# A change to a kernel

A Trainium2 kernel in raw Bass. Each change is traced through the code before it is run; then its result is given, and at the end why.

## The inputs

From the reference program:

~~~python
D_MODEL = 1024
BATCH = 1
SEQ = 256
DEPTH = 2
GRID_W = 64
CTX_LEN = 256
N_MIXERS = 2
N_MAMBA = (DEPTH + 1) // 2
N_HYENA = DEPTH // 2
DEEPNORM_ALPHA = (2 * DEPTH) ** 0.25
DEEPNORM_BETA = (8 * DEPTH) ** -0.25
LN_EPS = 1e-5
RMS_EPS = 1e-5
SSM_INNER = 2 * D_MODEL
SSM_HEAD_DIM = 64
SSM_HEADS = SSM_INNER // SSM_HEAD_DIM
SSM_GROUPS = 4
SSM_STATE = 128
SSM_CHUNK = 128
SSM_CONV = 3
SSM_CONV_DIM = SSM_INNER + 2 * SSM_GROUPS * SSM_STATE
SSM_IN_DIM = SSM_INNER + SSM_CONV_DIM + 2 * SSM_HEADS
HYENA_ORDER = 2
HYENA_SHORT = 3
HYENA_EMB = 33
HYENA_FF = 64
HYENA_INNER_MLPS = 2
HYENA_STEEP_DECAY = 0.3
HYENA_GENTLE_DECAY = 1.5
HYENA_TARGET = 1e-2
HYENA_NORM_EPS = 1e-6
PEER_HEADS = 8
PEER_NKEYS = 128
PEER_EXPERTS = PEER_NKEYS * PEER_NKEYS
PEER_DK = 256
PEER_TOPK = 16
PEER_BLOCK = 128
kernel_name = 'hybrid_ssd_hyena_peer_dit'
~~~

The reference program's inputs, by name, type and shape:

~~~text
x: float32 [1, 256, 1024]
c: float32 [1, 1024]
ctx: float32 [1, 256, 1024]
c_ctx: float32 [1024]
ada_w: float32 [2, 1024, 6144]
ada_b: float32 [2, 6144]
ln_g: float32 [2, 2, 1024]
ln_b: float32 [2, 2, 1024]
m_w_in: float32 [1, 1024, 5184]
m_conv_w: float32 [1, 3, 3, 3072]
m_conv_b: float32 [1, 3072]
m_a_log: float32 [1, 2, 32]
m_dt_bias: float32 [1, 2, 32]
m_d: float32 [1, 32]
m_norm_w: float32 [1, 2048]
m_w_out: float32 [1, 2048, 1024]
h_w_in: float32 [1, 1024, 3072]
h_conv_w: float32 [1, 3, 3072]
h_conv_b: float32 [1, 3072]
h_f_w1: float32 [1, 33, 64]
h_f_b1: float32 [1, 64]
h_f_w2: float32 [1, 2, 64, 64]
h_f_b2: float32 [1, 2, 64]
h_f_w3: float32 [1, 64, 4096]
h_freq: float32 [1, 64]
h_bias: float32 [1, 2, 1024]
h_w_out: float32 [1, 1024, 1024]
p_wq: float32 [2, 1024, 2048]
p_k1: float32 [2, 8, 128, 128]
p_k2: float32 [2, 8, 128, 128]
p_u: float32 [2, 16384, 1024]
p_v: float32 [2, 16384, 1024]
~~~

## The kernel

This version passes the check below. Parts that the changes do not touch are left out, as marked.

~~~python
import math
from contextlib import ExitStack
import concourse.bass as bass
from concourse import mybir
F32 = mybir.dt.float32
F32R = mybir.dt.float32r
U32 = mybir.dt.uint32
ACT = mybir.ActivationFunctionType
ALU = mybir.AluOpType
AX = mybir.AxisListType
P = 128
D = 1024
KD = D // P
T = 256
TT = T // P
GRID_W = 64
ROWS = T // GRID_W
DEPTH = 2
ALPHA = (2 * DEPTH) ** 0.25
EPS = 1e-5
INNER = 2 * D
HEADS = 32
HD = 64
GROUPS = 4
HPG = HEADS // GROUPS
GW = HPG * HD
XBC_CT = (INNER + 2 * GROUPS * P) // P
GATES = (2, 5)
UNITS0 = ((0, 1, 2, 3), tuple(range(4, 12)))
UNITS1 = ((0, 1, 2), tuple(range(3, 12)))
ORDER = 2
HY_EPS = 1e-6
HY_FF = 64
HY_EMB = 33
PH = 8
NK = 128
TOPK = 16
NROW = 2 * PH
BLK = 256
RING = 4
UV = 4
TC = 32
NTC = T // TC
OH = 8
OHR = 4
GI = 4
ROUND = 8
NROUND = (NK - ROUND) // ROUND
PEELED = 2
LOWEST = -3.0e38
V_CW, V_CB, V_NW = 0, 216, 240
V_HCW, V_HCB, V_HB, V_C, V_CC = 256, 328, 352, 368, 376
C_ID, C_LE, C_GE, C_LT, C_GT, C_ONE, C_IOTA = range(7)
H_FR, H_FI, H_BZ, H_C0, H_INV, H_WS, H_WD, H_W1 = 0, 512, 1024, 1280, 1536, 2560, 2688, 2816
H_COLS = 2944
(DC_F0, DC_F1, DC_F2, DC_B1, DC_B0, DC_B3, DC_IF2, DC_IF3, DC_IB2, DC_IB3, DC_TF2, DC_TB3) = range(12)
class BankPlan:
    def __init__(self):
        self.count = [0] * 8
        self.where = {}
    def use(self, key, bank, loop=None):
        assert key not in self.where, key
        self.where[key] = (bank, self.count[bank], 0)
        self.count[bank] += 1
    def loop(self, rounds, uses):
        per = [sum(b == bank for _, b in uses) for bank in range(8)]
        seen = [0] * 8
        for key, bank in uses:
            assert key not in self.where, key
            self.where[key] = (bank, self.count[bank] + seen[bank], per[bank])
            seen[bank] += 1
        for bank in range(8):
            self.count[bank] += rounds * per[bank]
    def __call__(self, key, i=0):
        bank, base, per = self.where[key]
        return bank, base + i * per if per else base
class Chain:
    def __init__(self, sem):
        self.sem, self.n, self.i, self.per = sem, 0, None, 0
    def __call__(self, instruction):
        instruction.then_inc(self.sem, 1)
        self.n += 1
        return self.value()
    def value(self):
        return self.n if self.i is None else self.n + self.i * self.per
    def enter(self, i, per):
        self.i, self.per, self.start = i, per, self.n
    def leave(self, rounds):
        assert self.n - self.start == self.per, (self.n - self.start, self.per)
        self.n = self.start + rounds * self.per
        self.i = None
def build_program(nc, A, out):
    ctx = ExitStack()
    with ctx:
        build_in(nc, A, out, ctx)
def build_in(nc, A, out, ctx):
    sems = {}
    def sem(name):
        if name not in sems:
            sems[name] = ctx.enter_context(nc.semaphore(name))
        return sems[name]
    def sb(scope, name, shape, dt=F32):
        return scope.enter_context(nc.sbuf_tensor(name, shape, dt))
# ... lines 104 to 106 left out
    wring = [sb(ctx, f"weight_block{s}", [P, 2048]) for s in range(RING)]
# ... lines 108 to 116 left out
    ps = [ctx.enter_context(nc.psum_tensor(f"bank{b}", [P, 512], F32)) for b in range(8)]
    ident = cst[:, C_ID, :]
    with ExitStack() as s:
        hT = sb(s, "mixer_input_T", [P, KD, 2 * T])
        bcT = sb(s, "BC_T", [P, 8, T])
        work = sb(s, "conv_work_or_state2", [P, 4096])
        xtok = sb(s, "x_tokens", [P, 4, INNER])
        btok = sb(s, "B_tokens", [P, 4, GROUPS * P])
        dtb = sb(s, "dt_bias_row", [1, 2 * HEADS])
        aneg = sb(s, "a_log_rows", [P, 2 * HEADS])
        dskip = sb(s, "d_skip_rows", [P, HEADS])
        dt_t = sb(s, "dt", [P, 4, 2 * HEADS])
        a_t = sb(s, "a", [P, 4, 2 * HEADS])
        dec = sb(s, "decays", [P, 12, HEADS])
        wst = sb(s, "state_weights", [P, 6, HEADS])
        aM = [sb(s, f"a_masked{j}", [P, HPG, P]) for j in range(2)]
        EM = [sb(s, f"decay_times_cb{j}", [P, HPG, P]) for j in range(2)]
        xw = [sb(s, f"x_weighted{j}", [P, INNER]) for j in range(2)]
        S1 = sb(s, "state_ctx", [P, 2, INNER])
        ss = sb(s, "rms", [P, 24])
    wdt = EM[0][:, 0:4, :].rearrange("p a b -> p (a b)").rearrange("p (k c) -> p k c", k=KD)
    cbm = btok[:, 0, 0:2 * P].rearrange("p (a b) -> p a b", a=2)
    ctxb = xw[0][:, :].rearrange("p (t d) -> p t d", t=TT)
    dtw = S1[:, 0, 0:1536].rearrange("p (n c) -> p n c", n=6)
    zs = [aM[j][:, 0:4, :].rearrange("p a b -> p (a b)") for j in range(2)]
    ubuf = [work[:, j * 1536:j * 1536 + 512] for j in range(2)]
    cacc = [work[:, j * 1536 + 512:j * 1536 + 1024] for j in range(2)]
    xc = [work[:, j * 1536 + 1024:j * 1536 + 1536] for j in range(2)]
    stg = hT[:, 0, 0:3 * P].rearrange("p (a b) -> p a b", a=3)
    fv = xtok[0:HY_FF, 3, 0:8]
    fw1 = xtok[0:HY_EMB, 3, 64:128]
    fw2 = xtok[0:HY_FF, 3, 128:256].rearrange("p (j b) -> p j b", j=2)
    feat = xtok[0:HY_EMB, 3, 256:512]
    hid = xtok[0:HY_FF, 3, 512:1536].rearrange("p (j t) -> p j t", j=4)
# ... lines 151 to 213 left out
    gdram = nc.dram_tensor("g_scratch", [P, NTC, NK * TC], F32).ap()
    hdram = nc.dram_tensor("hidden_scratch", [HY_FF, T], F32).ap()
# ... lines 216 to 220 left out
    def plan_ada(l, units, banks, tbanks):
        before = None
        for u in (*units, None):
            if u is not None:
                plan.use(("ada", l, u), banks[u % 2])
            if before is not None and before // 2 not in GATES:
                plan.use(("adaT", l, before), tbanks[before % 2])
            before = u
# ... lines 229 to 302 left out
    blocks = []
    def columns(w, c0):
        return w[:, c0:c0 + BLK].rearrange("(k p) c -> p k c", p=P)
    def rows(w, r0):
        return w[r0:r0 + 2 * P, :].rearrange("(k p) c -> p k c", p=P)
    first = {}
# ... lines 309 to 311 left out
    def by_count():
        used[0] += 1
        return w_used, used[0]
    def by_bank(key):
        b, n = plan(key)
        return full[b], n + 1
    def stage(name, aps, done):
        first[name] = len(blocks)
        blocks.extend(aps)
        block_done.extend(done(n) for n in range(len(aps)))
    def stage_ada(l, units):
        for u in units:
            stage(("ada", l, u), [columns(A["ada_w"][l], BLK * (2 * u + s)) for s in range(2)],
                  lambda n: by_bank(("ada", l, u)) if n else by_count())
    stage_ada(0, UNITS0[0])
    stage("xbc", [columns(A["m_w_in"][0], INNER + BLK * b) for b in (8, 9, 10, 11, *range(8))], lambda n: by_bank(("xbc", 2 * n + 1)))
    stage_ada(0, UNITS0[1])
    stage("z", [columns(A["m_w_in"][0], BLK * b) for b in range(8)], lambda n: by_bank(("z", n)))
    stage("mout", [rows(A["m_w_out"][0], 2 * P * b) for b in range(8)], lambda n: by_count() if n < 7 else by_bank(("mout", 3)))
    stage_ada(1, UNITS1[0])
    stage(("wq", 0), [columns(A["p_wq"][0], BLK * b) for b in range(8)], lambda n: by_bank(("q", 0, n)))
    stage_ada(1, UNITS1[1])
    stage("hin", [columns(A["h_w_in"][0], BLK * b) for b in range(12)], lambda n: by_bank(("hu", n)))
    stage("hout", [rows(A["h_w_out"][0], 2 * P * b) for b in range(4)], lambda n: by_count() if n < 3 else by_bank(("hout", 3)))
    stage(("wq", 1), [columns(A["p_wq"][1], BLK * b) for b in range(8)], lambda n: by_bank(("q", 1, n)))
    w_loaded = [sem(f"weight_block{s}_loaded") for s in range(RING)]
# ... lines 338 to 342 left out
    def phase_end(eng, n):
        eng.drain().then_inc(phase, 1)
        eng.wait_ge(phase, 5 * n)
    def wait_read(eng, key, i=0):
        b, n = plan(key, i)
        eng.wait_ge(read[b], n + 1)
    def wait_full(eng, key, i=0):
        b, n = plan(key, i)
        eng.wait_ge(full[b], n + 1)
        return b
    def place_free(eng, l, n, i):
        if n >= OHR:
            b, u = plan(("g", l, 2 * (n - OHR) + 1), i)
            eng.wait_ge(full[b], u + 1)
        else:
            b, u = plan(("g", l, 2 * (n + OHR) + 1), i)
            eng.wait_ge(full[b], u - 1)
    def tiles(eng, step):
        for off in range(PEELED):
            step(off, off)
        with eng.Fori(0, NROUND) as i:
            for off in range(PEELED, PEELED + ROUND):
                step(i * ROUND + off, off, i)
        for off in range(ROUND * NROUND + PEELED, NK):
            step(off, off)
    block = ctx.enter_context(nc.Block())
    @block.sync
    def _(sp):
        sp.dma_start(cst[:], A["constants"].rearrange("p (a b) -> p a b", a=7)).then_inc(sem("constants_in"), 16)
        cw = A["m_conv_w"][0].rearrange("i j (c b) -> (i j c) b", b=P)
        loads = [
            (stg[0:128, 0, :], cw[0:128]), (stg[0:88, 1, :], cw[128:216]),
            (stg[88:112, 1, :], A["m_conv_b"][0].rearrange("(c b) -> c b", b=P)),
            (stg[112:128, 1, :], A["m_norm_w"][0].rearrange("(c b) -> c b", b=P)),
            (stg[0:72, 2, :], A["h_conv_w"][0].rearrange("i (c b) -> (i c) b", b=P)),
# ... lines 378 to 389 left out
        ]:
            sp.dma_start(dst, src).then_inc(sem("filter_network_in"), 16)
        def weights(n0, n1):
            for n in range(n0, n1):
                if n >= RING:
                    sp.wait_ge(*block_done[n - RING])
                k = blocks[n].shape[1]
                dst = wring[n % RING][:, :].rearrange("p (k c) -> p k c", k=k)
                sp.dma_start(dst, blocks[n]).then_inc(w_loaded[n % RING], 16)
        def ln_rows(l, j):
            sp.wait_ge(sem("layer_norms_done"), 2 * l + j)
            sp.dma_start(lnb[:, 0, :], A["ln_g"][l, j].partition_broadcast(P)).then_inc(sem("ln_rows_in"), 16)
            sp.dma_start(lnb[:, 1, :], A["ln_b"][l, j].partition_broadcast(P)).then_inc(sem("ln_rows_in"), 16)
        weights(0, 4)
        sp.dma_start(ctxb, A["ctx"].rearrange("o (t p) d -> p (o t) d", p=P)).then_inc(sem("tokens_in"), 16)
        sp.dma_start(xres[:], A["x"].rearrange("o (t p) d -> p (o t) d", p=P)).then_inc(sem("tokens_in"), 16)
        sp.dma_start(wdt, A["m_w_in"][0][:, INNER + XBC_CT * P:].rearrange("(k p) c -> p k c", p=P)).then_inc(sem("dt_in"), 16)
        sp.dma_start(dtb[:], A["m_dt_bias"].rearrange("o a b -> o (a b)")).then_inc(sem("dt_in"), 16)
        sp.dma_start(aneg[:], A["m_a_log"].rearrange("o a b -> (o a b)").partition_broadcast(P)).then_inc(sem("dt_in"), 16)
        sp.dma_start(dskip[:], A["m_d"].rearrange("o b -> (o b)").partition_broadcast(P)).then_inc(sem("dt_in"), 16)
        ln_rows(0, 0)
        sp.wait_ge(sem("sine"), 3)
        sp.dma_start(hdram, hid[:, 0, :]).then_inc(sem("hidden_stored"), 16)
        weights(4, first[("wq", 0)] + 4)
        def peer(l):
            u, v = A["p_u"][l], A["p_v"][l]
            sp.dma_start(kraw[:, 0:PH, :], A["p_k1"][l].rearrange("h k d -> k h d")).then_inc(sem("keys_in"), 16)
            sp.dma_start(kraw[:, PH:, :], A["p_k2"][l].rearrange("h k d -> k h d")).then_inc(sem("keys_in"), 16)
            def tile(m, slot):
                sp.dma_start(uvring[slot][:, 0, :], u[bass.ds(m * P, P), :]).then_inc(uv_loaded[slot], 16)
                sp.dma_start(uvring[slot][:, 1, :], v[bass.ds(m * P, P), :]).then_inc(uv_loaded[slot], 16)
            def g_tiles(n, j):
                sp.dma_start(gt[j][:], gdram[:, :, bass.ds(n * GI * TC, GI * TC)]).then_inc(g_loaded[j], 16)
            weights(first[("wq", l)] + 4, first[("wq", l)] + 8)
            for m in range(UV):
                tile(m, m)
            ln_rows(l, 1)
            if l == 0:
                weights(first[("ada", 1, UNITS1[1][0])], first["hin"] + 4)
            phase_end(sp, 2 + 5 * l)
            phase_end(sp, 3 + 5 * l)
            for j in range(2):
                sp.wait_ge(g_stored[j], 16 + 16 * (l + 1) * (NTC // 2))
            g_tiles(0, 0)
            g_tiles(1, 1)
            def refill(m, slot):
                sp.wait_ge(sem("v_split"), m + (l * NK - UV + 1))
                sp.wait_ge(uv_loaded[slot], 32)
                tile(m, slot)
            with sp.Fori(0, NROUND) as i:
                for off in range(UV, UV + ROUND):
                    refill(i * ROUND + off, off % UV)
                    if off % GI == GI - 1:
                        n = (off + 1) // GI
                        sp.wait_ge(sem("gated"), i * ROUND + (l * NK + (n - 1) * GI))
                        sp.wait_ge(g_loaded[n % 2], 16)
                        g_tiles(i * 2 + n, n % 2)
            for m in range(UV + ROUND * NROUND, NK):
                refill(m, m % UV)
# ... lines 449 to 466 left out
    def _(pe):
        mm = nc.tensor.matmul
        order = {b: 0 for b in range(8)}
        def begin(key, i=0):
            b, n = plan(key, i)
            pe.wait_ge(read[b], n)
            return b
        def block_in(n):
            pe.wait_ge(w_loaded[n % RING], 16 * (n // RING + 1))
            return wring[n % RING]
        pe.wait_ge(sem("constants_in"), 16)
# ... lines 478 to 498 left out
        def modulation_columns(l, u):
            if u // 2 in GATES:
                return
            wait_read(pe, ("ada", l, u))
            b = begin(("adaT", l, u))
            for c in range(4):
                last = nc.tensor.transpose(ps[b][:, 2 * c:2 * c + 2], mrow[u % 2][:, c * P:(c + 1) * P], ident[0:2, 0:2])
            last.then_inc(full[b], 1)
        def modulation(l, units, before=lambda n: None):
            for n, u in enumerate(units):
                before(n)
                modulation_products(l, u)
                if n:
                    modulation_columns(l, units[n - 1])
            modulation_columns(l, units[-1])
        def filter_network(j):
            if j == 3:
                return
            b = begin(("hid", j))
            if j == 0:
                pe.wait_ge(sem("filter_network_in"), 112)
                last = mm(ps[b][0:HY_FF, 0:T], fw1, feat, start=True, stop=True)
            else:
                pe.wait_ge(sem("sine"), j)
                last = mm(ps[b][0:HY_FF, 0:T], fw2[:, j - 1, :], hid[:, 0, :], start=True, stop=True)
            last.then_inc(full[b], 1)
# ... lines 525 to 535 left out
        for k in range(KD):
            wait_read(pe, ("hT", k))
        for t in range(4):
            o = ps[b][:, t * 64:(t + 1) * 64]
            for k in range(KD):
                mm(o, hT[:, k, t * P:(t + 1) * P], wdt[:, k, :], start=(k == 0), stop=False)
            last = mm(o, cst[0:1, C_ONE, :], dtb[0:1, :], start=False, stop=True)
        last.then_inc(full[b], 1)
        for q in range(XBC_CT + 2):
            if q < XBC_CT:
                w = block_in(first["xbc"] + q // 2)
                b = begin(("xbc", q))
                for k in range(KD):
                    last = mm(ps[b][:, :], w[:, k * BLK + (q % 2) * P:k * BLK + (q % 2 + 1) * P], hT[:, k, :],
                              start=(k == 0), stop=(k == KD - 1))
                last.then_inc(full[b], 1)
            r = q - 2
            if 0 <= r < 4 or r >= 8:
                pe.wait_ge(sem("conv_silu"), r + 1)
                b = begin(("xT", r))
                for t in range(4):
                    last = nc.tensor.transpose(ps[b][:, t * P:(t + 1) * P], xc[r % 2][:, t * P:(t + 1) * P], ident)
                last.then_inc(full[b], 1)
        pe.wait_ge(sem("a_ready"), 1)
        b = begin("decay")
        F, B = slice(0, HEADS), slice(HEADS, 2 * HEADS)
# ... lines 562 to 570 left out
        for d in range(2):
            chunks = (0, 1, 2) if d == 0 else (1, 0, 3)
            for n, c in enumerate(chunks):
                j = 3 * d + n
                pe.wait_ge(sem("x_weighted"), j + 1)
                for g in range(GROUPS):
                    if n == 0:
# ... lines 578 to 588 left out
        for c in range(2):
            for g in range(GROUPS):
                ct_ = bcT[:, 4 + g, c * P:(c + 1) * P]
                for d in range(2):
# ... lines 593 to 595 left out
                    st = states[:, d, g * GW:(g + 1) * GW]
                    mm(ps[b][:, :], ct_, st, start=True, stop=True).then_inc(full[b], 1)
                b = begin(("cb", c, g))
                mm(ps[b][:, 0:P], bcT[:, g, c * P:(c + 1) * P], ct_, start=True, stop=True).then_inc(full[b], 1)
                for d in range(2):
                    pe.wait_ge(sem("a_masked"), 2 * (4 * c + g) + d + 1)
                    for h in range(HPG):
                        if h % 4 == 0:
# ... lines 604 to 628 left out
        for j in range(8):
# ... lines 630 to 634 left out
            last.then_inc(full[b], 1)
        def project(name, keys, lhs, kts, ready):
            for k in range(kts):
                ready(k)
# ... lines 639 to 648 left out
        project("mout", [("mout", j) for j in range(4)], lambda k, t: uT[:, k, t * P:(t + 1) * P], 16,
                lambda k: wait_read(pe, ("uT", k // 2)))
        modulation(1, UNITS1[0])
        phase_end(pe, 1)
# ... lines 653 to 669 left out
            def queries(r):
                w = block_in(first[("wq", l)] + r)
                b = begin(("q", l, r))
                for c in range(2):
                    for k in range(KD):
                        last = mm(ps[b][:, c * T:(c + 1) * T], w[:, k * BLK + c * P:k * BLK + (c + 1) * P], tT[:, k, :],
                                  start=(k == 0), stop=(k == KD - 1))
                last.then_inc(full[b], 1)
            def scores(r):
                wait_read(pe, ("q", l, r))
                b = begin(("sc", l, r))
                for t in range(TT):
                    for a in range(2):
                        last = mm(ps[b][:, (2 * t + a) * P:(2 * t + a + 1) * P], qT[r % 2][:, a, t * P:(t + 1) * P], kT[:, PH * a + r, :],
                                  start=True, stop=True)
                last.then_inc(full[b], 1)
# ... lines 686 to 719 left out
            def transpose_u(m, off, h):
                slot = off % UV
                pe.wait_ge(read[4 + h], m + base[4 + h])
                if h == 0:
                    pe.wait_ge(uv_loaded[slot], (m - slot) * 8 + 32 * (l * (NK // UV) + 1))
                for k in range(4):
                    last = nc.tensor.transpose(ps[4 + h][:, k * P:(k + 1) * P], uvring[slot][:, 0, (4 * h + k) * P:(4 * h + k + 1) * P], ident)
                last.then_inc(full[4 + h], 1)
# ... lines 728 to 742 left out
            def step(m, off, i=None):
                if off != NK - 1:
                    transpose_u(m + 1, off + 1, 0)
                j = off % 2
                half_m = (off // 2) if i is None else i * (ROUND // 2) + off // 2
                pe.wait_ge(read[6 + j], half_m + base[6 + j])
                for h in range(2):
                    pe.wait_ge(read[4 + h], m + (base[4 + h] + 1))
                if off == 0:
                    pe.wait_ge(sem("t_split"), l + 1)
                n = 0
                for k in range(KD):
                    for lhs, rhs in ((UThi, tThi), (UThi, tTlo), (UTlo, tThi)):
                        last = mm(ps[6 + j][:, 0:T], lhs[j][:, k, :], rhs[:, k, :], start=(n == 0), stop=(n == 3 * KD - 1))
                        n += 1
                last.then_inc(full[6 + j], 1)
                if off != NK - 1:
                    transpose_u(m + 1, off + 1, 1)
                if off != 0:
                    combine(m - 1, off - 1)
# ... lines 763 to 770 left out
        for t in range(TT):
            for o in range(ORDER):
                for h in range(2):
                    for side in range(2):
                        b = begin(("hflt", n, side))
                        c = o * 2 * D + side * D + h * 512
                        mm(ps[b][:, :], hidden[:, t * P:(t + 1) * P], w3[:, c:c + 512], start=True, stop=True).then_inc(full[b], 1)
                    n += 1
        pe.wait_ge(sem("filter_sides"), 2 * TT * ORDER)
# ... lines 780 to 804 left out
        for j in range(4):
            wait_read(pe, ("hhT", j))
        for n in range(12):
            w = block_in(first["hin"] + n)
# ... lines 809 to 814 left out
        for o in range(ORDER):
# ... lines 816 to 837 left out
            for c2 in range(4):
# ... lines 839 to 842 left out
                                  hc[:, H_INV + k * T:H_INV + (k + 1) * T], start=(k == 0), stop=(k == 3))
                last.then_inc(full[b], 1)
        project("hout", [("hout", j) for j in range(4)], lambda k, t: huT[:, 16 + k, t * P:(t + 1) * P], 8,
                lambda k: pe.wait_ge(sem("order_done"), 8 + k + 1))
        phase_end(pe, 6)
        peer(1)
    @block.gpsimd
    def _(pool):
        tt = nc.gpsimd.tensor_tensor
        pool.wait_ge(sem("a_ready"), 1)
        for c in range(2):
            for g in range(GROUPS):
                for d in range(2):
                    if c + g:
                        wait_full(pool, ("seg", c - (g == 0), (g - 1) % GROUPS, d, 1))
                    a = a_t[:, 2 + c, d * HEADS + g * HPG:d * HEADS + (g + 1) * HPG]
                    tt(aM[d][:, :, :], a.unsqueeze(2).to_broadcast([P, HPG, P]),
                       cst[:, (C_GT, C_LT)[d], :].unsqueeze(1).to_broadcast([P, HPG, P]), ALU.mult).then_inc(sem("a_masked"), 1)
            pool.wait_ge(sem("x_dt"), 2 * (c + 1))
            x3 = xtok[:, 2 + c, :].rearrange("p (h d) -> p h d", h=HEADS)
            tt(x3, x3, dskip[:].unsqueeze(2).to_broadcast([P, HEADS, HD]), ALU.mult).then_inc(sem("x_skip"), 1)
        phase_end(pool, 1)
        def peer(l):
            def sums(r):
                pool.wait_ge(sem("keys_selected"), PH * l + r + 1)
                if r >= 2:
                    pool.wait_ge(sem("pairs_selected"), PH * l + r - 1)
                v = topv[r % 2][:, :, :].rearrange("p (t a) k -> p t a k", a=2)
                shape = [P, TOPK, TOPK]
                for t in range(TT):
                    last = tt(cand[r % 2][:, t, :].rearrange("p (a b) -> p a b", a=TOPK), v[:, t, 0, :].unsqueeze(2).to_broadcast(shape),
                              v[:, t, 1, :].unsqueeze(1).to_broadcast(shape), ALU.add)
                last.then_inc(sem("pair_sums"), 1)
            def weigh(r):
                pool.wait_ge(sem("pairs_selected"), PH * l + r + 1)
                for n in range(2 * TT):
                    p = pick[r % 2][:, n, :, :]
                    last = tt(p, p, topf[r % 3][:, n, :].unsqueeze(1).to_broadcast([P, TOPK, TOPK]), ALU.mult)
                last.then_inc(sem("positions_weighed"), 1)
            for r in range(PH + 1):
                if r < PH:
                    sums(r)
                if r >= 1:
                    weigh(r - 1)
            phase_end(pool, 2 + 5 * l)
            groups = 2 * TC // OH
            with pool.Fori(0, NTC // 2) as i:
                for n in range(groups):
                    pool.wait_ge(sem("one_hot_second"), i * groups + (l * T // OH + n + 1))
                    tt(oneb[n % OHR][:, :, :], oneb[n % OHR][:, :, :],
                       selT[:, 2, bass.ds(i * (2 * TC) + n * OH, OH)].unsqueeze(2).to_broadcast([P, OH, NK]),
                       ALU.mult).then_inc(sem("one_hot_gated"), 1)
            phase_end(pool, 3 + 5 * l)
        peer(0)
        phase_end(pool, 4)
        phase_end(pool, 5)
        for o in range(ORDER):
            for h in range(2):
                pool.wait_ge(sem("filter_norm"), 2 * o + h + 1)
                for tile in range(5):
                    wait_read(pool, ("hspec", 5 * (2 * o + h) + tile))
                    s_ = Hs[:, o, tile, h * 512:(h + 1) * 512]
                    tt(s_, s_, rsn[:, 2 * o + h, :], ALU.mult).then_inc(sem("spectra_normed"), 1)
        phase_end(pool, 6)
        peer(1)
    @block.scalar
    def _(act):
        step = Chain(sem("scalar_steps"))
        f = nc.scalar.activation
        def copy_out(key, out_, in_=None, func=ACT.Copy, **kw):
            b = wait_full(act, key)
            f(out_, ps[b][:, :] if in_ is None else in_(ps[b]), func, **kw).then_inc(read[b], 1)
        wait_read(act, "vecs")
        f(s_col[:, :, :], vec[:, V_C:V_C + 2 * KD].rearrange("p (j k) -> p k j", j=2), ACT.Silu).then_inc(sem("silu_c"), 1)
        def copy_modulation(l, u):
            part = u // 2
            if part in GATES:
                g = 0 if part == GATES[0] else 1 + l
                copy_out(("ada", l, u), gate[g][:, (u % 2) * 512:(u % 2 + 1) * 512])
            else:
                copy_out(("ada", l, u), mrow[u % 2][:, :], lambda b: b[0:2, :], bias=1.0 if part in (1, 4) else 0.0)
        def copy_modulation_columns(l, u):
            part, k = u // 2, 4 * (u % 2)
            if part not in GATES:
                copy_out(("adaT", l, u), ada[l][:, (0, 1, None, 2, 3)[part], k:k + 4, :], lambda b: b[:, 0:8].rearrange("p (k j) -> p k j", j=2))
        def modulation(l, units, before=lambda n: None):
            for n, u in enumerate(units):
                before(n)
                copy_modulation(l, u)
                if n:
                    copy_modulation_columns(l, units[n - 1])
            copy_modulation_columns(l, units[-1])
        def sine(j):
            if j < 3:
                act.wait_ge(sem("sine_argument"), j + 1)
                f(hid[:, 0, :], hid[:, 3, :], ACT.Sin).then_inc(sem("sine"), 1)
        modulation(0, UNITS0[0], sine)
        act.wait_ge(sem("dt_in"), 64)
        n = step(f(aneg[:], aneg[:], ACT.Exp))
        wait_read(act, "dt")
        n = step(f(dtw[:, 1, :], dtw[:, 0, :], ACT.Abs))
        act.wait_ge(step.sem, n)
        n = step(f(dtw[:, 1, :], dtw[:, 1, :], ACT.Exp, scale=-1.0))
        act.wait_ge(sem("dt_plus_one"), 1)
        n = step(f(dtw[:, 3, :], dtw[:, 2, :], ACT.Ln))
        DT_EXP, DT_LOG = n - 1, n
        assert (DT_EXP, DT_LOG) == (3, 4)
        for q in range(XBC_CT + 2):
            if q < XBC_CT:
                if q >= 2:
                    act.wait_ge(sem("conv_done"), q - 1)
                copy_out(("xbc", q), ubuf[q % 2])
            r = q - 1
            if 0 <= r < XBC_CT:
                act.wait_ge(sem("conv_done"), r + 1)
                if r >= 2 and (r - 2 < 4 or r - 2 >= 8):
                    wait_full(act, ("xT", r - 2))
                if r < 4:
                    f(bcT[:, r, :], cacc[r % 2][:, T:2 * T], ACT.Silu)
                if r < 4 or r >= 8:
                    f(xc[r % 2], cacc[r % 2], ACT.Silu).then_inc(sem("conv_silu"), 1)
                else:
# ... lines 965 to 1002 left out
        def layer_norm(l, j):
            act.wait_ge(sem("ln_variance"), 2 * l + j + 1)
            f(small[:, :, 15], small[:, :, 14], ACT.Sqrt).then_inc(sem("ln_root"), 1)
# ... lines 1006 to 1008 left out
        def peer(l):
            for j in range(4):
                wait_read(act, ("tT", l, j))
                f(tThi[:, 2 * j:2 * j + 2, :], tT[:, 2 * j:2 * j + 2, :], ACT.Copy).then_inc(sem("t_hi"), 1)
            for j in range(4):
                copy_out(("kT", l, j), kT[:, 4 * j:4 * j + 4, :].rearrange("p a b -> p (a b)"))
            def copy_queries(r):
                if r >= 2:
                    wait_full(act, ("sc", l, r - 2))
                copy_out(("q", l, r), qT[r % 2][:, :, :].rearrange("p a t -> p (a t)"))
# ... lines 1019 to 1033 left out
            with act.Fori(0, NTC // 2) as i:
                for c in range(2):
                    act.wait_ge(g_stored[c], i * 16 + (16 + 16 * l * (NTC // 2)))
                    for n in range(TC // 4):
# ... lines 1038 to 1040 left out
                        f(gch[:, c, :, 4 * n:4 * n + 4].rearrange("p i t -> p t i"), ps[b][:, :].rearrange("p (t i) -> p t i", t=4),
                          ACT.Copy).then_inc(read[b], 1)
                    for n in range(TC // 4):
                        wait_read(act, ("g", l, c * (TC // 4) + n), i)
# ... lines 1045 to 1050 left out
            def split_u(m, off, h):
                j = off % 2
                act.wait_ge(full[4 + h], m + (base[4 + h] + 1))
                if off >= 2 and h == 0:
                    act.wait_ge(full[6 + j], half(m, off) + base[6 + j])
                f(UThi[j][:, 4 * h:4 * h + 4, :].rearrange("p a b -> p (a b)"), ps[4 + h][:, :], ACT.Copy).then_inc(sem("u_hi"), 1)
            loop = [None]
            def half(m, off):
                return off // 2 if loop[0] is None else loop[0] * (ROUND // 2) + off // 2
            def tile_step(m, off, i=None):
# ... lines 1061 to 1067 left out
                if off >= 2:
                    act.wait_ge(sem("combined"), m + (l * (NK - 1) - 1))
                f(Vhi[j][:], uvring[slot][:, 1, :], ACT.Copy).then_inc(sem("v_hi"), 1)
                if not last_tile:
                    split_u(m + 1, off + 1, 1)
# ... lines 1073 to 1116 left out
    def _(dve):
        step = Chain(sem("vector_steps"))
        V = nc.vector
        tt, ts, stt = V.tensor_tensor, V.tensor_scalar, V.scalar_tensor_tensor
        def after(n):
            dve.wait_ge(step.sem, n)
        def bc(ap, n, width):
            return ap.unsqueeze(2).to_broadcast([P, n, width])
# ... lines 1125 to 1127 left out
        V.tensor_copy(s_rep[:, :, :], s_col[:, :, 0:1].to_broadcast([P, KD, P])).then_inc(sem("silu_c_rows"), 1)
        def modulate(key, dsts, l, pair):
            for u in range(4):
                wait_read(dve, ("adaT", l, 6 * pair + u))
            for j in range(4):
                b = wait_full(dve, key + (j,))
                for c in range(2):
                    k = 2 * j + c
                    last = ts(dsts[:, k, :], ps[b][:, c * T:(c + 1) * T], ada[l][:, 2 * pair + 1, k, 0:1], ada[l][:, 2 * pair, k, 0:1], ALU.mult, ALU.add)
                last.then_inc(read[b], 1)
# ... lines 1138 to 1153 left out
            ts(hid[:, 3, :], hid[:, 1, :], 3.1415925, -3.1415925, ALU.min, ALU.max).then_inc(sem("sine_argument"), 1)
        for u in range(4):
            wait_read(dve, ("adaT", 0, u))
        for k in range(KD):
            b = wait_full(dve, ("hT", k))
            for half_, j in ((0, 1), (1, 0)):
                last = ts(hT[:, k, half_ * T:(half_ + 1) * T], ps[b][:, half_ * T:(half_ + 1) * T],
                          ada[0][:, 1, k, j:j + 1], ada[0][:, 0, k, j:j + 1], ALU.mult, ALU.add)
            last.then_inc(read[b], 1)
        b = wait_full(dve, "dt")
        V.tensor_copy(dtw[:, 0, :], ps[b][:, 0:256]).then_inc(read[b], 1)
        dve.wait_ge(sem("scalar_steps"), 3)
        ts(dtw[:, 2, :], dtw[:, 1, :], 1.0, None, ALU.add).then_inc(sem("dt_plus_one"), 1)
        dve.wait_ge(sem("dt_plus_one"), 1)
        n = step(ts(dtw[:, 4, :], dtw[:, 2, :], -1.0, None, ALU.add))
        after(n)
        n = step(ts(dtw[:, 5, :], dtw[:, 4, :], 0.0, None, ALU.is_equal))
        after(n)
        n = step(tt(dtw[:, 4, :], dtw[:, 4, :], dtw[:, 5, :], ALU.add))
# ... lines 1173 to 1182 left out
        after(n)
        stt(a_t[:, :, :], dt_t[:, :, :], -1.0, aneg[:].unsqueeze(1).to_broadcast([P, 4, 2 * HEADS]), ALU.mult, ALU.mult).then_inc(sem("a_ready"), 1)
        for q in range(XBC_CT):
            ct = 16 + q if q < 8 else q - 8
            u, acc = ubuf[q % 2], cacc[q % 2]
            wait_read(dve, ("xbc", q))
            if q >= 2:
                dve.wait_ge(sem("conv_silu"), q - 1)
            def tap(i, j):
                return vec[:, V_CW + (3 * i + j) * 24 + ct:V_CW + (3 * i + j) * 24 + ct + 1]
# ... lines 1193 to 1220 left out
        def weigh(dst, c, w):
            return tt(dst.rearrange("p (h d) -> p h d", h=HEADS), xtok[:, c, :].rearrange("p (h d) -> p h d", h=HEADS),
                      bc(w, HEADS, HD), ALU.mult)
        def later_state(d):
            for g in range(GROUPS):
                wait_read(dve, ("S1", d, g))
                s2 = S2[:, d, g * GW:(g + 1) * GW]
                t_ = dec[:, (DC_TF2, DC_TB3)[d], g * HPG:(g + 1) * HPG]
                n = step(tt(s2.rearrange("p (h d) -> p h d", h=HPG), S1[:, d, g * GW:(g + 1) * GW].rearrange("p (h d) -> p h d", h=HPG),
                            bc(t_, HPG, HD), ALU.mult))
                b = wait_full(dve, ("S2", d, g))
                after(n)
                tt(s2, s2, ps[b][:, :], ALU.add).then_inc(read[b], 1)
        for j, (dc, c, d) in enumerate(cols):
            if j in (2, 5):
                dve.wait_ge(sem("x_weighted_first_used"), d + 1)
            elif j == 3:
                wait_full(dve, ("S1", 0, GROUPS - 1))
            elif j == 4:
                wait_full(dve, ("S2", 0, GROUPS - 1))
            weigh(xw[j % 2][:, :], c, wst[:, j, :]).then_inc(sem("x_weighted"), 1)
            if j == 2:
                later_state(0)
        later_state(1)
        for c in range(2):
            if c == 0:
                wait_full(dve, ("S1", 1, GROUPS - 1))
                wait_full(dve, ("S2", 1, GROUPS - 1))
            else:
                wait_full(dve, ("ydiag", 0, GROUPS - 1))
            for d in range(2):
                weigh(xw[d][:, :], 2 + c, dt_t[:, 2 + c, d * HEADS:(d + 1) * HEADS]).then_inc(sem("x_dt"), 1)
            for g in range(GROUPS):
                y = yv[:, c, g * GW:(g + 1) * GW]
# ... lines 1255 to 1259 left out
                for d in range(2):
                    for h in range(2):
                        wait_read(dve, ("seg", c, g, d, h))
                    tt(EM[d][:, :, :], EM[d][:, :, :], cbm[:, d, :].unsqueeze(1).to_broadcast([P, HPG, P]), ALU.mult).then_inc(sem("mixing_ready"), 1)
                for d in range(2):
                    b = wait_full(dve, ("yoff", c, g, d))
                    e = dec[:, (DC_IF2, DC_IB2)[d] + c, g * HPG:(g + 1) * HPG]
                    o = y if d == 0 else lnt[:, 0, :]
                    tt(o.rearrange("p (h d) -> p h d", h=HPG), ps[b][:, :].rearrange("p (h d) -> p h d", h=HPG), bc(e, HPG, HD), ALU.mult).then_inc(read[b], 1)
                for d in range(2):
                    wait_read(dve, ("yoff", c, g, d))
# ... lines 1271 to 1339 left out
        def select_keys(l, r):
            wait_read(dve, ("sc", l, r))
            if r >= 2:
                dve.wait_ge(sem("pair_sums"), PH * l + r - 1)
            if r >= 3:
                dve.wait_ge(sem("positions_weighed"), PH * l + r - 2)
            j = r % 2
            best(4, lambda n: sc[j][:, n, :], lambda n: left[:, n, :], lambda n: topv[j][:, n, :], lambda n: topi[j][:, n, :])
            V.tensor_copy(topf[r % 3][:, :, :], topi[j][:, :, :]).then_inc(sem("keys_selected"), 1)
        def select_pairs(l, r):
            dve.wait_ge(sem("pair_sums"), PH * l + r + 1)
            j = r % 2
            best(TT, lambda t: cand[j][:, t, :], lambda t: cand_left[:, t, :], lambda t: selv[:, t, r, :], lambda t: seli[:, t, :])
            step(ts(posr[:, :, 0, :], seli[:, :, :], 4, None, ALU.logical_shift_right))
            n = step(ts(posr[:, :, 1, :], seli[:, :, :], 15, None, ALU.bitwise_and))
            after(n)
            n = step(V.tensor_copy(posf[:, :, :, :], posr[:, :, :, :]))
            after(n)
            tt(pick[j][:, :, :, :].rearrange("p n k a -> p (n k) a"), cst[:, C_IOTA, 0:TOPK].unsqueeze(1).to_broadcast([P, 4 * TOPK, TOPK]),
               bc(posf[:, :, :, :].rearrange("p t a k -> p (t a k)"), 4 * TOPK, TOPK), ALU.is_equal).then_inc(sem("pairs_selected"), 1)
        def selected_keys(l, r):
            dve.wait_ge(sem("positions_weighed"), PH * l + r + 1)
            for t in range(TT):
                n = step(V.tensor_reduce(seltok[:, t, 0:2, r * TOPK:(r + 1) * TOPK], pick[r % 2][:, 2 * t:2 * t + 2, :, :], AX.X, ALU.add))
            after(n)
        def peer(l):
# ... lines 1366 to 1381 left out
            sums = ksum[:, :, :, :].rearrange("p j t h -> p j (t h)")
            tt(flat, flat, bc(sums[:, 0, :], TT * PH, TOPK), ALU.subtract).then_inc(sem("gate_shifted"), 1)
            dve.wait_ge(sem("gate_exp"), l + 1)
            n = step(V.tensor_reduce(sums[:, 0, :], flat, AX.X, ALU.add))
# ... lines 1386 to 1408 left out
            def split_u(m, off, h):
                j = off % 2
                dve.wait_ge(sem("u_hi"), m * 2 + (2 * l * NK + h + 1))
                c = slice(4 * h, 4 * h + 4)
                tt(UTlo[j][:, c, :].rearrange("p a b -> p (a b)"), ps[4 + h][:, :], UThi[j][:, c, :].rearrange("p a b -> p (a b)").bitcast(F32),
                   ALU.subtract).then_inc(read[4 + h], 1)
            def tile_step(m, off, i=None):
                j = off % 2
# ... lines 1417 to 1420 left out
                dve.wait_ge(sem("v_hi"), m + (l * NK + 1))
                tt(Vlo[j][:], uvring[slot][:, 1, :], Vhi[j][:].bitcast(F32), ALU.subtract).then_inc(sem("v_split"), 1)
                if off != NK - 1:
                    split_u(m + 1, off + 1, 1)
# ... lines 1425 to 1432 left out
                dve.wait_ge(sem("w_hi"), m + (l * NK + 1))
                tt(Wlo[j][:], gw[j][:], Whi[j][:].bitcast(F32), ALU.subtract).then_inc(sem("w_split"), 1)
            for h in range(2):
                split_u(0, 0, h)
# ... lines 1437 to 1440 left out
        for t in range(TT):
            dve.wait_ge(sem("lag_decay"), t + 1)
            for o in range(ORDER):
                for h in range(2):
# ... lines 1445 to 1450 left out
                        wait_read(dve, ("hflt", n, side))
                    tt(sd[:, 0, t, o, h * 512:(h + 1) * 512], lnt[:, 0, :], lnt[:, 1, :], ALU.add)
                    tt(sd[:, 1, t, o, h * 512:(h + 1) * 512], lnt[:, 0, :], lnt[:, 1, :], ALU.subtract).then_inc(sem("filter_sides"), 1)
                    n += 1
        dve.wait_ge(sem("filter_sides"), n)
        layer_norm(0, 1, [("peer_out", 0, j) for j in range(4)])
        for m in range(2 * ORDER):
            b = wait_full(dve, ("hnorm", m))
            ts(rsn[:, m, :], ps[b][:, :], HY_EPS, None, ALU.add).then_inc(read[b], 1)
        for m in range(2 * ORDER):
            dve.wait_ge(sem("norm_root"), m + 1)
            V.reciprocal(rsn[:, m, :], rsn[:, m, :]).then_inc(sem("filter_norm"), 1)
        phase_end(dve, 5)
        modulate(("hhT",), hhT, 1, 0)
        for m in range(12):
            wait_read(dve, ("hu", m))
            for c in range(2):
                ct = 2 * m + c
                u, o = hub[m % 2][:, c, :], huT[:, ct, :]
                def tap(j):
                    return vec[:, V_HCW + 24 * j + ct:V_HCW + 24 * j + ct + 1]
                n = step(ts(o, u, tap(1), vec[:, V_HCB + ct:V_HCB + ct + 1], ALU.mult, ALU.add))
                after(n)
# ... lines 1474 to 1477 left out
        for o in range(ORDER):
            for n in range(4):
# ... lines 1480 to 1491 left out
                after(k)
                tt(Yf[:, fr, c], ytm[:, 0, :], ytm[:, 1, :], ALU.subtract).then_inc(sem("spectrum_done"), 1)
                wait_read(dve, ("vs", o, n, 0))
                wait_read(dve, ("vs", o, n, 1))
# ... lines 1496 to 1532 left out
    def parts(m):
        return m.reshape(-1, P, m.shape[1]).transpose(1, 0, 2).reshape(P, -1)
# ... lines 1535 to 1560 left out
INPUTS = ["x", "c", "ctx", "c_ctx", "ada_w", "ada_b", "ln_g", "ln_b", "m_w_in", "m_conv_w", "m_conv_b", "m_a_log",
          "m_dt_bias", "m_d", "m_norm_w", "m_w_out", "h_w_in", "h_conv_w", "h_conv_b", "h_f_w1", "h_f_b1", "h_f_w2",
          "h_f_b2", "h_f_w3", "h_freq", "h_bias", "h_w_out", "p_wq", "p_k1", "p_k2", "p_u", "p_v"]
def kernel(**inputs):
# ... lines 1565 to 1570 left out
    for name, a in given.items():
        arrays[f"in_{name}"] = a
        aps[name] = nc.dram_tensor(f"in_{name}", a.shape, mybir.dt.from_np(a.dtype), kind="ExternalInput").ap()
    out = nc.dram_tensor("out_x", (1, T, D), F32, kind="ExternalOutput").ap()
# ... lines 1575 to 1578 left out
~~~

## The check

Each version is built for the chip and then run in the instruction-level simulator with its race detector on. The run must end, and the outputs must be finite and agree with the reference within bounds. A version can fail by a data race, a semaphore race, a deadlock, NaN or inf, wrong values, a read of memory that it has not written, or a refusal by the build. The simulator fills memory that was never written with NaN and refuses most reads of bytes that still belong to an earlier tile. The race detector takes semaphore waits and drains, with what follows from them, as order. Queue order serves between TensorE's matmuls and transposes, except in the row-tile case below; on another engine it does not order a compute instruction's write after an earlier compute instruction's read, whatever the distance. It also counts as data races, when nothing orders them, two engines on one PSUM bank and 32-partition quadrant, reads included; two matmuls from different row tiles of one tiling mode into one bank and quadrant; and two Pool instructions in which different Q7 cores both read or both write the same 16 partitions, the cores being counted from each operand's start partition. A wait on an engine's compute instruction covers its earlier compute instructions. Most reads of SBUF or PSUM bytes last written under another tensor's name are refused, padding included.

## Change 1, to the kernel above

~~~diff
--- before.py
+++ after.py
@@ -129,15 +129,21 @@
         a_t = sb(s, "a", [P, 4, 2 * HEADS])
         dec = sb(s, "decays", [P, 12, HEADS])
         wst = sb(s, "state_weights", [P, 6, HEADS])
-        aM = [sb(s, f"a_masked{j}", [P, HPG, P]) for j in range(2)]
-        EM = [sb(s, f"decay_times_cb{j}", [P, HPG, P]) for j in range(2)]
-        xw = [sb(s, f"x_weighted{j}", [P, INNER]) for j in range(2)]
-        S1 = sb(s, "state_ctx", [P, 2, INNER])
         ss = sb(s, "rms", [P, 24])
-    wdt = EM[0][:, 0:4, :].rearrange("p a b -> p (a b)").rearrange("p (k c) -> p k c", k=KD)
+        with ExitStack() as q:
+            hThi = sb(q, "mixer_input_T_hi", [P, KD, 2 * T], F32R)
+            hTlo = sb(q, "mixer_input_T_lo", [P, KD, 2 * T], F32R)
+            whi = [sb(q, f"weights_hi{j}", [P, KD, P], F32R) for j in range(2)]
+            wlo = [sb(q, f"weights_lo{j}", [P, KD, P], F32R) for j in range(2)]
+        with ExitStack() as q:
+            aM = [sb(q, f"a_masked{j}", [P, HPG, P]) for j in range(2)]
+            EM = [sb(q, f"decay_times_cb{j}", [P, HPG, P]) for j in range(2)]
+            xw = [sb(q, f"x_weighted{j}", [P, INNER]) for j in range(2)]
+            S1 = sb(q, "state_ctx", [P, 2, INNER])
+    ctxb = xtok[:, 0, :].rearrange("p (t d) -> p t d", t=TT)
+    wdt = xtok[:, 1, 0:KD * 2 * HEADS].rearrange("p (k c) -> p k c", k=KD)
+    dtw = xtok[:, 2, 0:1536].rearrange("p (n c) -> p n c", n=6)
     cbm = btok[:, 0, 0:2 * P].rearrange("p (a b) -> p a b", a=2)
-    ctxb = xw[0][:, :].rearrange("p (t d) -> p t d", t=TT)
-    dtw = S1[:, 0, 0:1536].rearrange("p (n c) -> p n c", n=6)
     zs = [aM[j][:, 0:4, :].rearrange("p a b -> p (a b)") for j in range(2)]
     ubuf = [work[:, j * 1536:j * 1536 + 512] for j in range(2)]
     cacc = [work[:, j * 1536 + 512:j * 1536 + 1024] for j in range(2)]
@@ -324,7 +330,7 @@
             stage(("ada", l, u), [columns(A["ada_w"][l], BLK * (2 * u + s)) for s in range(2)],
                   lambda n: by_bank(("ada", l, u)) if n else by_count())
     stage_ada(0, UNITS0[0])
-    stage("xbc", [columns(A["m_w_in"][0], INNER + BLK * b) for b in (8, 9, 10, 11, *range(8))], lambda n: by_bank(("xbc", 2 * n + 1)))
+    stage("xbc", [columns(A["m_w_in"][0], INNER + BLK * b) for b in (8, 9, 10, 11, *range(8))], lambda n: (sem("weights_lo"), 2 * (n + 1)))
     stage_ada(0, UNITS0[1])
     stage("z", [columns(A["m_w_in"][0], BLK * b) for b in range(8)], lambda n: by_bank(("z", n)))
     stage("mout", [rows(A["m_w_out"][0], 2 * P * b) for b in range(8)], lambda n: by_count() if n < 7 else by_bank(("mout", 3)))
@@ -365,6 +371,8 @@
                 step(i * ROUND + off, off, i)
         for off in range(ROUND * NROUND + PEELED, NK):
             step(off, off)
+    def half_block(n0, q):
+        return wring[(n0 + q // 2) % RING][:, :].rearrange("p (k c) -> p k c", k=KD)[:, :, (q % 2) * P:(q % 2 + 1) * P]
     block = ctx.enter_context(nc.Block())
     @block.sync
     def _(sp):
@@ -408,9 +416,10 @@
         sp.dma_start(aneg[:], A["m_a_log"].rearrange("o a b -> (o a b)").partition_broadcast(P)).then_inc(sem("dt_in"), 16)
         sp.dma_start(dskip[:], A["m_d"].rearrange("o b -> (o b)").partition_broadcast(P)).then_inc(sem("dt_in"), 16)
         ln_rows(0, 0)
+        weights(4, first["xbc"] + 2)
         sp.wait_ge(sem("sine"), 3)
         sp.dma_start(hdram, hid[:, 0, :]).then_inc(sem("hidden_stored"), 16)
-        weights(4, first[("wq", 0)] + 4)
+        weights(first["xbc"] + 2, first[("wq", 0)] + 4)
         def peer(l):
             u, v = A["p_u"][l], A["p_v"][l]
             sp.dma_start(kraw[:, 0:PH, :], A["p_k1"][l].rearrange("h k d -> k h d")).then_inc(sem("keys_in"), 16)
@@ -543,11 +552,13 @@
         last.then_inc(full[b], 1)
         for q in range(XBC_CT + 2):
             if q < XBC_CT:
-                w = block_in(first["xbc"] + q // 2)
+                pe.wait_ge(sem("weights_lo"), q + 1)
+                if q == 0:
+                    pe.wait_ge(sem("mixer_input_split"), 1)
                 b = begin(("xbc", q))
                 for k in range(KD):
-                    last = mm(ps[b][:, :], w[:, k * BLK + (q % 2) * P:k * BLK + (q % 2 + 1) * P], hT[:, k, :],
-                              start=(k == 0), stop=(k == KD - 1))
+                    for n, (lhs, rhs) in enumerate(((whi, hThi), (whi, hTlo), (wlo, hThi))):
+                        last = mm(ps[b][:, :], lhs[q % 2][:, k, :], rhs[:, k, :], start=(k + n == 0), stop=(k == KD - 1 and n == 2))
                 last.then_inc(full[b], 1)
             r = q - 2
             if 0 <= r < 4 or r >= 8:
@@ -849,6 +860,11 @@
     @block.gpsimd
     def _(pool):
         tt = nc.gpsimd.tensor_tensor
+        for q in range(XBC_CT):
+            pool.wait_ge(sem("weights_hi"), q + 1)
+            tt(wlo[q % 2][:, :, :], half_block(first["xbc"], q), whi[q % 2][:, :, :].bitcast(F32),
+               ALU.subtract).then_inc(sem("weights_lo"), 1)
+        wait_full(pool, ("xbc", XBC_CT - 1))
         pool.wait_ge(sem("a_ready"), 1)
         for c in range(2):
             for g in range(GROUPS):
@@ -937,6 +953,19 @@
                 act.wait_ge(sem("sine_argument"), j + 1)
                 f(hid[:, 0, :], hid[:, 3, :], ACT.Sin).then_inc(sem("sine"), 1)
         modulation(0, UNITS0[0], sine)
+        for k in range(KD):
+            wait_read(act, ("hT", k))
+            f(hThi[:, k, :], hT[:, k, :], ACT.Copy).then_inc(sem("mixer_input_hi"), 1)
+        def weights_hi(q):
+            if q >= XBC_CT:
+                return
+            n = first["xbc"] + q // 2
+            act.wait_ge(w_loaded[n % RING], 16 * (n // RING + 1))
+            if q >= 2:
+                wait_full(act, ("xbc", q - 2))
+            f(whi[q % 2][:, :, :], half_block(first["xbc"], q), ACT.Copy).then_inc(sem("weights_hi"), 1)
+        for q in range(2):
+            weights_hi(q)
         act.wait_ge(sem("dt_in"), 64)
         n = step(f(aneg[:], aneg[:], ACT.Exp))
         wait_read(act, "dt")
@@ -952,6 +981,7 @@
                 if q >= 2:
                     act.wait_ge(sem("conv_done"), q - 1)
                 copy_out(("xbc", q), ubuf[q % 2])
+                weights_hi(q + 2)
             r = q - 1
             if 0 <= r < XBC_CT:
                 act.wait_ge(sem("conv_done"), r + 1)
@@ -1160,6 +1190,10 @@
                 last = ts(hT[:, k, half_ * T:(half_ + 1) * T], ps[b][:, half_ * T:(half_ + 1) * T],
                           ada[0][:, 1, k, j:j + 1], ada[0][:, 0, k, j:j + 1], ALU.mult, ALU.add)
             last.then_inc(read[b], 1)
+        for k in range(KD):
+            dve.wait_ge(sem("mixer_input_hi"), k + 1)
+            last = tt(hTlo[:, k, :], hT[:, k, :], hThi[:, k, :].bitcast(F32), ALU.subtract)
+        last.then_inc(sem("mixer_input_split"), 1)
         b = wait_full(dve, "dt")
         V.tensor_copy(dtw[:, 0, :], ps[b][:, 0:256]).then_inc(read[b], 1)
         dve.wait_ge(sem("scalar_steps"), 3)
@@ -1457,11 +1491,11 @@
         for m in range(2 * ORDER):
             b = wait_full(dve, ("hnorm", m))
             ts(rsn[:, m, :], ps[b][:, :], HY_EPS, None, ALU.add).then_inc(read[b], 1)
+        phase_end(dve, 5)
+        modulate(("hhT",), hhT, 1, 0)
         for m in range(2 * ORDER):
             dve.wait_ge(sem("norm_root"), m + 1)
             V.reciprocal(rsn[:, m, :], rsn[:, m, :]).then_inc(sem("filter_norm"), 1)
-        phase_end(dve, 5)
-        modulate(("hhT",), hhT, 1, 0)
         for m in range(12):
             wait_read(dve, ("hu", m))
             for c in range(2):
~~~

### Trace

1. The hunks in order.
 - Scope: `ss` moves ahead. Two nested scopes share one address: `hThi`/`hTlo`/`whi`/`wlo` (F32R) and `aM`/`EM`/`xw`/`S1`. `ctxb`, `wdt`, `dtw` become views of `xtok[:, 0..2]`.
 - `stage("xbc")`: block release becomes `weights_lo >= 2(n+1)`.
 - `half_block`: a new [P, 8, 128] view of a ring slot.
 - sync: blocks 4..9 are issued before the `sine` wait.
 - PE: the xbc product becomes three F32R products per k, behind `weights_lo` and `mixer_input_split`.
 - Pool: 24 subtractions into `wlo`, then a wait on the last xbc.
 - Scalar: `hThi` copies, `weights_hi`.
 - Vector: `hTlo`; later, `phase_end(dve, 5)` and `modulate` go ahead of the reciprocals.

2. Space. First nested scope: `hThi` and `hTlo` are 8*512*4 = 16384 bytes each, `whi` and `wlo` are four times 4096, so 49152. Second: `aM` and `EM` four times 4096, `xw` two times 8192, `S1` 16384, so 49152. The growth is zero and `ss` merely changes place. Overlay: 0-16K is `hThi` against `aM`, `EM`; 16-32K is `hTlo` against `xw`; 32-48K is `whi`, `wlo` against `S1`.

3. New views. `ctxb` takes 2*1024 = 2048 columns, the whole of `xtok[:, 0]`. `wdt` takes 8*64 = 512, `dtw` 6*256 = 1536 of 2048. The filter views stay in `xtok[.., 3, ..]`, so nothing overlaps. Writers before readers: the DMAs counted by `tokens_in` and `dt_in`, and vector's `tensor_copy(dtw[:, 0, :], ...)`, all under the name `xtok`.

4. Can x tokens overwrite these views too early? Tokens of x come from `("xT", r)` with r >= 8; the copying lines are left out, but a copy out of that bank needs its `full`. PE makes it after `conv_silu >= r + 1`, which scalar raises after `conv_done >= r + 1`, which vector raises after all its `dtw` reads and `a_ready`. Scalar's `dtw` steps precede its `conv_silu`. PE read `wdt` and `ctxb` before those transposes. A wait on an engine's compute instruction covers its earlier compute instructions, so even a vector write after vector reads is ordered through this loop.

5. Ring counts. `UNITS0[0]` has 4 units, 8 blocks, so `first["xbc"]` = 8 and xbc holds 8..19. q = 0: block 8, slot 0, scalar waits `w_loaded[0] >= 48`, the third load there. q = 23: block 19, slot 3, `>= 80`, the fifth. Block 12 reuses slot 0 after `weights_lo >= 2`, that is after Pool finished q = 0 and 1; Pool waited `weights_hi`, so scalar's reads are done also. Block 23 waits 2*12 = 24, the total. PE no longer reads the ring for xbc. `by_count` numbers are untouched, since xbc used `by_bank` before.

6. Pool reads `half_block` without a `w_loaded` wait. Is the DMA ordered before it? `pool.wait_ge(sem("weights_hi"), q + 1)` follows scalar's copy, itself behind the `w_loaded` wait, so the order carries over.

7. The two-deep hi and lo buffers. q = 0, 1: fresh. q = 2: scalar waits `full` of xbc 0 before rewriting `whi[0]`; PE reached that only after `weights_lo >= 1`, so Pool's read of `whi[0]` is covered. Pool's `wlo[0]` rewrite waits `weights_hi >= 3`, which inherits PE's completion of xbc 0. q = 23 repeats this with xbc 21. The Trainium skill's page on GpSimd warns that consecutive Pool instructions do not synchronise the cores; here all operands start at partition 0, so each core keeps its own 16 partitions.

8. Does the new pipeline wait on itself? Scalar does `weights_hi(0)`, `(1)`, the dt steps, then at each q `copy_out(xbc q)` and `weights_hi(q + 2)`. xbc q needs `weights_lo >= q + 1`, hence `weights_hi(q)`, issued two turns earlier. At q = 0 PE also needs `mixer_input_split`: vector needs `mixer_input_hi` 1..8, which scalar raises before `weights_hi(0)`. Those copies need `hT` reads by vector, which need adaT copies scalar made in `modulation`. PE's dt product waits for the `hT` reads and precedes xbc. At q = 22, 23 `weights_hi` returns. No cycle appears.

9. Sync order. Blocks 4..9 wait `block_done[0..5]`, units 0, 1 and 2 of the first modulation. PE's `filter_network(2)` needs `sine` 2 and earlier DMAs, never `hidden_stored`. Block 8 and 9 therefore load, then the `sine >= 3` wait passes, since scalar's third sine depends on nothing later on the sync queue.

10. Overlay hand-over.
 - Pool writes `aM` after `wait_full(pool, ("xbc", 23))`. PE's last `hThi` read is done; vector's `hThi` reads precede `mixer_input_split`, which PE waited for.
 - `EM` is made from the seg banks, downstream of `a_masked`.
 - Vector writes `xw` after `wait_read(dve, ("xbc", 23))`, which scalar raises after PE's last product, so `hTlo` is free.
 - `S1` is filled from PE products that need `x_weighted`, later still than Pool's final read.
 
 Each new tensor is rewritten under its own name before it is read.

11. Aliases of `hT`. Its readers up to xbc 0 now include scalar, vector and PE's dt product; PE's z products read it later. The first three precede xbc 0 through `mixer_input_split` or PE order; the z products follow xbc, so a later reuse behind z remains ordered.

12. Operands. Scalar's Copy into F32R and a subtraction with `.bitcast(F32)` appear already as `UThi` and `UTlo`. The new part is Pool writing F32R from SBUF operands; there is no PSUM operand, and elementwise subtraction on Pool needs only SBUF. The PE output is 512 fp32, one bank; start is true only for k = n = 0, stop only for k = 7, n = 2. Dropping lo*lo loses a product of two small residues, so the values should stay close.

13. The moved reciprocals. Before the change vector waited `norm_root` 1..4 ahead of its phase 5 arrival, so scalar raises `norm_root` without passing phase 5. After the change that still holds. Pool asks for `filter_norm` only after `phase_end(pool, 5)`. `modulate` needs PE's hhT and adaT reads, and nothing printed makes those need `filter_norm`. `rsn` must survive phase 5 in both versions, as Pool reads it there. Part of scalar's code here is left out.

14. Weighing. No race, cycle or stale name came out of the printed lines. The riskiest new access is Pool's `aM` write over `hThi`, closed by `wait_full(pool, ("xbc", XBC_CT - 1))`. Residual risk lies in the F32R write on Pool at the build and in the unseen `xT` copies. The forecast is a pass.

Verdict before the run: it passes the check (chance of passing: 86 in 100).

### Result

The version passed the check.

## Why change 1 passed

A near version failed with a data race:

~~~text
RaceCondition: Single-core race (core 0)
WRITE(a_masked0) without proper synchronization with prior op READ(mixer_input_T_hi) which is PE instruction #757, but this WRITE is only synchronized with PE instructions through #750.
Prior Instruction I-1568 :  PE Matmult out=[dt.float32@bank2_set:[[512, 128], [1, 512]]] in=[dt.float32r@mixer_input_T_hi_set:[[4096, 128], [1, 512]], dt.float32r@weights_lo0_set:[[1024, 128], [1, 128]]] start_tensor_calc=False stop_tensor_calc=False tile_size=(128, 128) tile_position=(0, 0) 
[cut]
~~~

From that version to this one:

~~~diff
--- before.py
+++ after.py
@@ -865,4 +865,5 @@
             tt(wlo[q % 2][:, :, :], half_block(first["xbc"], q), whi[q % 2][:, :, :].bitcast(F32),
                ALU.subtract).then_inc(sem("weights_lo"), 1)
+        wait_full(pool, ("xbc", XBC_CT - 1))
         pool.wait_ge(sem("a_ready"), 1)
         for c in range(2):
~~~

The weakest point is Pool's first `aM` write. `aM` now lies on the bytes of `hThi`, which PE reads in every xbc product. After its loop Pool holds `weights_hi >= 24`; scalar raised the 24th after `wait_full(act, ("xbc", q - 2))` with q = 23, so that covers PE through xbc 21 only. `a_ready` adds nothing about xbc 22 or 23, since vector raises it before its conv loop. `wait_full(pool, ("xbc", XBC_CT - 1))` waits for the last matmul of xbc 23, and a wait on a compute instruction covers the earlier compute instructions on its engine.

The near version lacks just this line. Its message names the pair: a write of `a_masked0` against PE's read of `mixer_input_T_hi` in #757, with order only through #750. The other operand, `weights_lo0`, means an even q; likely q = 22, k = 0: four transposes after #750, then the third product. The rule is the checker's: a write and another engine's access to the same bytes need a wait between them that covers the earlier one, whatever the tensors' names. On a chip (not run) the engines are likewise independent without semaphores, so late products could read mask data.

The other overlays close too: `xw` waits for scalar's read of xbc 23, and `S1` is filled after `x_weighted`.

The trace in hindsight. The forecast was right. Step 10 decided it: it set Pool's `aM` write against `hThi` and closed it with the wait on xbc 23, and step 14 named that access as the riskiest. Step 7 supplied the other half, that the buffer waits reach back only to xbc 21 for q = 23.

Steps 4 and 13 rest partly on left-out lines, and step 9's claim about `hidden_stored` does too. Step 9 also did not follow the delayed `hdram` DMA, which reads `hid` in `xtok[.., 3, ..]`, against the later x tokens there. The pass settles, for the checker, that doubt, the `xT` copies and the F32R output on Pool at the build.

To carry over. When a new buffer is laid over a matmul operand, trace the overwriting engine's waits to the operand's last read; a two-deep buffer's waits reach only the product two turns back.
